# A change to a kernel

A Trainium2 kernel in Tile. Each change is traced through the code before it is run; then its result is given, and at the end why.

## The inputs

From the reference program:

~~~python
D_MODEL = 1024
BATCH = 1
SEQ = 256
DEPTH = 2
GRID_W = 64
CTX_LEN = 256
N_MIXERS = 3
N_POOL_LAYERS = len(range(0, DEPTH, N_MIXERS))
N_DIFF_LAYERS = len(range(1, DEPTH, N_MIXERS))
N_NAT_LAYERS = len(range(2, DEPTH, N_MIXERS))
D_FF = ((8 * D_MODEL // 3 + 255) // 256) * 256
N_MOD = 9
POOL_WINDOWS = (2, 4, 8, 16)
POOL_GROUPS = len(POOL_WINDOWS)
POOL_GW = D_MODEL // POOL_GROUPS
DIFF_HEADS = 8
DIFF_HD = D_MODEL // DIFF_HEADS // 2
NAT_HEADS = 16
NAT_HD = D_MODEL // NAT_HEADS
NAT_WIN_ROWS = 8
NAT_WIN_COLS = 16
ROPE_THETA = 10000.0
Q_BLOCK = 128
NORM_EPS = 1e-6
HEAD_DIM = 64
N_A_LAYERS = DEPTH // 2
N_B_LAYERS = DEPTH - N_A_LAYERS
MEM_LEN = 256
MEM_HEADS = 4
MEM_W = MEM_HEADS * HEAD_DIM
RWKV_HEADS = (D_MODEL - MEM_W) // HEAD_DIM
RWKV_W = RWKV_HEADS * HEAD_DIM
DECAY_LORA = 64
AAA_LORA = 64
GATE_LORA = 128
RWKV_SHIFT_W = 3 * RWKV_W + DECAY_LORA + AAA_LORA + GATE_LORA
A_IN_W = RWKV_SHIFT_W + MEM_W
DIL_GROUP_HEADS = 4
BLOCK = 128
def setup_inputs(seed=0):
    out = dict(first_inputs(seed))
    for name, value in second_inputs(seed + 1).items():
        if name != "x":
            out[name + "_2"] = value
    return out
def setup_inputs(seed=0):
    import zlib
    import numpy as np
    out = dict(_drawn_inputs(seed))
    spreads = {}
    factors = {'ffn_pre_norm_2': 4.526,
     'mix_norm_2': 3.098,
     'ffn_post_norm_2': 5.571,
     'mem_norm_2': 8.0,
     'mem_q_norm_2': 8.0,
     'mem_k_norm_2': 8.0,
     'a_w_up_2': 4.593,
     'a_a0_2': 3.288,
     'a_kk_scale_2': 51.008,
     'a_k_a_2': 5.88,
     'a_lnx_g_2': 26.386,
     'a_lnx_b_2': 53.551,
     'b_q_norm_2': 8.0,
     'kv_norm_2': 8.0,
     'kv_k_norm_2': 8.0,
     'rel_bias_2': 12.093}
    for name, (base, spread) in spreads.items():
        noise = np.random.default_rng([zlib.crc32(name.encode()), seed]).standard_normal(out[name].shape)
        drawn = base * np.exp(spread * noise) if base else spread * noise
        out[name] = __import__('jax').numpy.asarray(drawn.astype(out[name].dtype))
    for name, factor in factors.items():
        out[name] = (out[name] * factor).astype(out[name].dtype)
    return out
~~~

## The kernel

This version passes the check below. Parts that the changes do not touch are left out, as marked.

~~~python
import math
from contextlib import ExitStack
import concourse.bass as bass
import concourse.tile as tile
from concourse import mybir
from concourse._compat import with_exitstack
F32 = mybir.dt.float32
F32R = mybir.dt.float32r
I32 = mybir.dt.int32
U8 = mybir.dt.uint8
AF = mybir.ActivationFunctionType
ALU = mybir.AluOpType
AX = mybir.AxisListType
PSUM = bass.MemoryType.PSUM
DRAM = bass.MemoryType.DRAM
D = 1024
NC = 8
T = 256
FF = 2816
HALF = 11
EPS = 1e-6
LNX_EPS = 64e-5
LAM_INIT = 0.8 - 0.6 * math.exp(-0.3)
CONSTS = {1: [("perm", 128), ("cos", 256), ("sin", 256)],
          2: [("blk", 128), ("blk2", 2), ("smask", 256), ("gmask", 128), ("xmask", 128), ("eye", 64), ("hsel", 128)]}
NCONST = {i: sum(w for _, w in c) for i, c in CONSTS.items()}
MAGIC = 0x5F3759DF
# ... lines 28 to 34 stand in the diff
        self.drp = self.pool("drp", 1, space=DRAM)
        self.rawp, self.whp, self.wlp = self.pool("rawp", 2), self.pool("whp", 3), self.pool("wlp", 3)
        nc = self.nc
        self.ones = self.cst.tile([128, 128], F32, name="ones")
        nc.vector.memset(self.ones, 1.0)
        self.magic = self.cst.tile([128, 1], I32, name="magic")
# ... lines 41 to 57 stand in the diff
        o = 0
        for n, w in CONSTS[i]:
            setattr(self, n, t[:, o:o + w])
            o += w
        if i == 2:
            self.levels = self.page(U8, name="levels", n=12 * 128, role="lv")
            for j in range(3):
                p = self.page(name="lvf", role="x")
                self.nc.sync.dma_start(out=p, in_=self.a["levels"][:, j * 512:j * 512 + 512])
                self.nc.scalar.copy(out=self.levels[:, j * 512:j * 512 + 512], in_=p)
    def load_first(self):
# ... lines 69 to 71 left out
        self.ident = self.cst.tile([128, 128], F32, name="ident")
        nc.sync.dma_start(out=self.ident, in_=self.a["ident"])
    def page(self, dt=F32, name="pg", n=512, role=None):
        role = role or ("g" if n > 272 else "hp")
        return self.pages[role].tile([128, n], dt, tag=role, name=name)
    def bank(self, name, role="s", n=512):
        pool, tag = self.banks[role]
        return pool.tile([128, n], F32, tag=tag, name=name)
    def mm(self, name):
        return self.bank(name, "m")
    def ms(self, name):
        return self.bank(name, "s")
    def sm(self, shape, name="sm", tag=None):
        return self.smp.tile(shape, F32, tag=tag or name, name=name)
    def wblk(self, src, n):
        nc = self.nc
        raw = self.rawp.tile([128, 2048], F32, tag="raw", name="raw")
        nc.sync.dma_start(out=raw[:, :n], in_=src)
        hi = self.whp.tile([128, 2048], F32R, tag="hi", name="whi")
        lo = self.wlp.tile([128, 2048], F32R, tag="lo", name="wlo")
        h = n // 2
        for s in (slice(0, h), slice(h, n)):
            nc.scalar.copy(out=hi[:, s], in_=raw[:, s])
            nc.vector.tensor_sub(lo[:, s], raw[:, s], hi[:, s].bitcast(F32))
        return hi, lo
    def mac3(self, out, wh, wl, xh, xl, start, stop):
        mmul = self.nc.tensor.matmul
        mmul(out, lhsT=wh, rhs=xh, start=start, stop=False)
        mmul(out, lhsT=wh, rhs=xl, start=False, stop=False)
        mmul(out, lhsT=wl, rhs=xh, start=False, stop=stop)
    def split(self, hi, lo, x):
        self.nc.scalar.copy(out=hi, in_=x)
        self.nc.vector.tensor_sub(lo, x, hi.bitcast(F32))
# ... lines 105 to 107 left out
    def rsqrt(self, out, v, n, tag="rs"):
        nc = self.nc
        y = self.sm([128, n], tag + "_y")
        u = self.sm([128, n], tag + "_u")
        vi, yi = v.bitcast(I32), y.bitcast(I32)
        nc.vector.tensor_scalar(out=yi, in0=vi, scalar1=1, scalar2=None, op0=ALU.logical_shift_right)
        nc.vector.tensor_sub(yi, self.magic.to_broadcast([128, n]), yi)
        for i in range(3):
# ... lines 116 to 118 left out
            nc.vector.scalar_tensor_tensor(out=o, in0=u, scalar=1.5, in1=y, op0=ALU.add, op1=ALU.mult)
    def stats(self, x, bc=True):
        nc = self.nc
        acc = self.page(name="acc", n=256, role="st")
        for k in range(NC):
            if k == 0:
                nc.scalar.square(out=acc, in_=x[k])
            else:
                q = self.page(name="sq", n=256, role="st")
                nc.scalar.square(out=q, in_=x[k])
                nc.vector.tensor_add(acc, acc, q)
        ps = self.ms("ssp")
        for t in range(2):
            nc.tensor.matmul(ps[:, t:t + 1], lhsT=acc[:, t * 128:(t + 1) * 128], rhs=self.ones[:, 0:1], start=True, stop=True)
        v = self.sm([128, 2], "st_v")
        nc.vector.tensor_scalar(out=v, in0=ps[:, 0:2], scalar1=1.0 / D, scalar2=EPS, op0=ALU.mult, op1=ALU.add)
        r = self.sm([128, 2], "st_r")
        self.rsqrt(r, v, 2)
        if not bc:
            return r, None
        dg = self.page(name="dg", n=256, role="st")
        for t in range(2):
            nc.vector.tensor_scalar(out=dg[:, t * 128:(t + 1) * 128], in0=self.ident, scalar1=r[:, t:t + 1], scalar2=None, op0=ALU.mult)
        pb = self.ms("rbp")
        nc.tensor.matmul(pb[:, 0:T], lhsT=self.ones, rhs=dg, start=True, stop=True)
        rb = self.page(name="rb", n=256, role="st")
        nc.scalar.copy(out=rb, in_=pb[:, 0:T])
        return r, rb
# ... lines 147 to 159 left out
        for g, ps in ((0, pg), (1, pu)):
# ... lines 161 to 166 left out
        nc.scalar.copy(out=gh[:, sl], in_=sg[:, :n])
        nc.vector.tensor_sub(gl[:, sl], sg[:, :n], gh[:, sl].bitcast(F32))
    def ffn_first(self, s, x, w_in, w_out, gm, streams, post, lead=2, tail=2, fill=(), early=0):
# ... lines 170 to 172 left out
        parts = [slice(c, c + T) for c in streams]
# ... lines 174 to 221 left out
    def ada_setup(self):
# ... lines 223 to 225 left out
        self.sc = self.cst.tile([128, NC, 32], F32, name="sc")
# ... lines 227 to 229 left out
    def ada_steps(self, l, r, pools=()):
# ... lines 231 to 233 left out
        def step(k):
# ... lines 235 to 240 left out
                nc.tensor.matmul(box["ps"][32 * j:32 * j + 32, :], lhsT=self.sc[:, k, :], rhs=raw[:, j * 512:(j + 1) * 512],
                                 start=k == 0, stop=k == NC - 1, tile_position=(0, 32 * j))
            if k == NC - 1:
# ... lines 244 to 246 left out
                pt = self.ms("adt")
# ... lines 248 to 255 left out
    def vec(self, name, i=0, n=1):
        o = VEC[name] + i
        return self.vecs[:, o:o + n]
# ... lines 259 to 296 left out
    def diff_attention(self, s, xh, xl, norm1, wqkv, wo, gate):
# ... lines 298 to 300 left out
        dl = self.vec("diff_lam", 0, 4)
# ... lines 302 to 312 left out
        def rope(out, ps):
            x = self.page(name="rx", n=256, role="qt")
            nc.scalar.copy(out=x, in_=ps)
            pr = self.mm("prot")
# ... lines 317 to 321 left out
        def fm(ps, w, e, sl):
            for k in range(NC):
                c = slice(k * 256 + e * 128, k * 256 + e * 128 + 128)
                self.mac3(ps, w[0][:, c], w[1][:, c], xh[k][:, sl], xl[k][:, sl], k == 0, k == NC - 1)
# ... lines 326 to 331 left out
        for b in range(4):
            q, kt, v = {}, {}, {}
            wk = self.wblk(wqkv[4 + b], 2048)
            wq = self.wblk(wqkv[b], 2048)
# ... lines 336 to 361 left out
            po = self.bank("po", "a")
            l = self.sm([128, 4, 2], "al")
            for e in range(2):
                for t in range(2):
                    n = e * 2 + t
                    mx = self.sm([128, 2], "amx")
                    ex = []
                    for j in range(2):
                        ps = self.bank("psc", "a")
                        pr = slice(64 * j, 64 * j + 64)
# ... lines 372 to 382 left out
                    pt = self.bank("pat", "a")
# ... lines 384 to 390 left out
            ss = self.sm([128, 4], "ass")
# ... lines 392 to 405 left out
            pt = self.bank("pot", "a")
# ... lines 407 to 420 left out
    def first_block(self, s, loads):
# ... lines 422 to 427 left out
        st = {}
# ... lines 429 to 443 left out
        def parts():
            return [self.page(F32R, "xh", role="x") for _ in range(NC)], [self.page(F32R, "xl", role="x") for _ in range(NC)]
        def post(i):
            st[i] = self.stats([t[i] for t in s])
        for l in range(2):
# ... lines 449 to 469 left out
            else:
                x = parts()
                norm = mod_norm(1, 1, 3, x, "A11")
                norm(0)
                self.stage("att", dict(a=4), oh=8, pr=8, at=6, qt=8, hp=5)
# ... lines 475 to 477 left out
                x = parts()
                self.ffn_first(s, (mod_norm(1, 2, 6, x, "A12"), *x), w_in(1, 1), w_out(1, 1), (1, 8), (0,), post)
        for k in range(NC):
            nc.vector.scalar_tensor_tensor(out=s[k][0], in0=s[k][0], scalar=self.vec("final_g", k), in1=st[0][1], op0=ALU.mult, op1=ALU.mult)
    def gained(self, s, gain):
        out = []
        for k in range(NC):
            p = self.page(F32R, "xg", role="x")
            self.scaled_split(p[:, 0:T], p[:, T:2 * T], s[k], gain(k))
            out.append((p[:, 0:T], p[:, T:2 * T]))
        return out
    def fm(self, ps, w, e, x, n=NC, wc=256):
        for k in range(n):
            c = slice(k * wc + e * 128, k * wc + e * 128 + 128)
            self.mac3(ps, w[0][:, c], w[1][:, c], *x[k], k == 0, k == n - 1)
    def tm(self, ps, w, t, x):
        for k in range(NC):
            c = slice(k * 256, k * 256 + 256)
            xt = [q[:, t * 128:t * 128 + 128] for q in x[k]]
            self.mac3(ps, *xt, w[0][:, c], w[1][:, c], k == 0, k == NC - 1)
    def ffn_second(self, s, gain, w_in, w_out, before=None):
        nc = self.nc
        x = self.gained(s, gain)
        rb = self.stats(s)[1]
        g = []
        for j in range(2 * HALF):
            w = self.wblk(w_in[j], 2048)
            pg, pu = self.mm("pg_"), self.bank("pu_", "f")
            self.fm(pg[:, :T], w, 0, x)
            self.fm(pu[:, :T], w, 1, x)
# ... lines 508 to 513 left out
            g.append((p[:, 0:T], p[:, T:2 * T]))
            self.split(*g[j], m)
        for d in range(NC):
            ps = self.mm("py")
            for half in range(2):
                w = self.wblk(w_out[half * NC + d], HALF * 128)
                for k in range(HALF):
                    c = slice(k * 128, k * 128 + 128)
                    self.mac3(ps[:, :T], w[0][:, c], w[1][:, c], *g[half * HALF + k], half == 0 and k == 0, half == 1 and k == HALF - 1)
            nc.vector.scalar_tensor_tensor(out=s[d], in0=ps[:, :T], scalar=0.5, in1=s[d], op0=ALU.mult, op1=ALU.add)
    def head_kv(self, x, r, w, nb, role):
        nc = self.nc
        ks, vs = [], []
        for b in range(2 * nb):
            wb = self.wblk(w[b], 2048)
            ps = self.mm("pkv")
# ... lines 530 to 534 left out
            if b >= nb:
                vs.append(o)
                continue
            sq = self.page(name="kvs")
            nc.scalar.square(out=sq, in_=o)
            ss = self.sm([128, 8], "kss")
            nc.vector.reduce_sum(ss, sq.rearrange("p (h d) -> p h d", d=64), axis=AX.X)
            nc.vector.tensor_scalar(out=ss, in0=ss, scalar1=1.0 / 64, scalar2=EPS, op0=ALU.mult, op1=ALU.add)
            self.rsqrt(ss, ss, 8, "rh")
            nc.vector.tensor_tensor(out=o.rearrange("p (h d) -> p h d", d=64), in0=o.rearrange("p (h d) -> p h d", d=64),
                                    in1=ss.rearrange("p (h o) -> p h o", o=1).to_broadcast([128, 8, 64]), op=ALU.mult)
            pt = self.ms("pkt")
            for e in range(2):
                for t in range(2):
                    nc.tensor.transpose(pt[:, e * T + t * 128:e * T + t * 128 + 128], o[:, t * T + e * 128:t * T + e * 128 + 128], self.ident)
            kt = self.page(name="kvt", role=role)
# ... lines 551 to 561 stand in the diff
        return q
    def query_scale(self, ss, r, n, name):
        nc = self.nc
        v = self.sm([128, 2, n], name + "v")
        f = v.rearrange("p t n -> p (t n)")
        if r is None:
            nc.vector.tensor_scalar(out=v, in0=ss, scalar1=1.0 / 64, scalar2=EPS, op0=ALU.mult, op1=ALU.add)
            self.rsqrt(f, f, 2 * n, name)
            nc.vector.tensor_scalar(out=f, in0=f, scalar1=0.125, scalar2=None, op0=ALU.mult)
            return v
        rr = self.sm([128, 2], "qrr")
        nc.vector.tensor_tensor(out=rr, in0=r, in1=r, op=ALU.mult)
        for t in range(2):
            nc.vector.tensor_scalar(out=v[:, t, :], in0=ss[:, t, :], scalar1=rr[:, t:t + 1], scalar2=1.0 / 64, op0=ALU.mult, op1=ALU.mult)
        nc.vector.tensor_scalar(out=v, in0=v, scalar1=EPS, scalar2=None, op0=ALU.add)
        self.rsqrt(f, f, 2 * n, name)
        for t in range(2):
            nc.vector.tensor_scalar(out=v[:, t, :], in0=v[:, t, :], scalar1=r[:, t:t + 1], scalar2=0.125, op0=ALU.mult, op1=ALU.mult)
        return v
    def attend_out(self, po, l, out, role):
        nc = self.nc
        rl = self.sm([128, 8], "rl")
        nc.vector.reciprocal(rl, l)
        o = self.page(name="ao", role=role)
        nc.vector.tensor_tensor(out=o.rearrange("p (h d) -> p h d", d=64), in0=po.rearrange("p (h d) -> p h d", d=64),
                                in1=rl.rearrange("p (h o) -> p h o", o=1).to_broadcast([128, 8, 64]), op=ALU.mult)
        pt = self.ms("aot")
        for e in range(2):
            for t in range(2):
                nc.tensor.transpose(pt[:, e * T + t * 128:e * T + t * 128 + 128], o[:, t * T + e * 128:t * T + e * 128 + 128], self.ident)
        for e in range(2):
            self.split(*out[e], pt[:, e * T:e * T + T])
    def mem_attention(self, q, sc, kv, out, role, bank):
        nc = self.nc
        kt, v = kv[0][0], kv[1][0]
        po = self.ms("mpo")
        l = self.sm([128, 8], "ml")
        for h in range(4):
            pr = slice(64 * (h % 2), 64 * (h % 2) + 64)
            ps = self.bank("mps", bank)
            for t in range(2):
                nc.tensor.matmul(ps[:, t * T:t * T + T], lhsT=q[h // 2][pr, t * 128:t * 128 + 128], rhs=kt[pr, (h // 2) * T:(h // 2) * T + T], start=True, stop=True)
            mx = self.sm([128, 2], "mmx")
            nc.vector.reduce_max(mx, ps.rearrange("p (t k) -> p t k", t=2), axis=AX.X)
            nc.vector.scalar_tensor_tensor(out=mx, in0=mx, scalar=-1.0, in1=sc[:, :, h], op0=ALU.mult, op1=ALU.mult)
            ex = self.page(name="mex", role=role)
            for t in range(2):
                nc.scalar.activation(out=ex[:, t * T:t * T + T], in_=ps[:, t * T:t * T + T], func=AF.Exp, bias=mx[:, t:t + 1], scale=sc[:, t, h:h + 1], accum_out=l[:, t * 4 + h:t * 4 + h + 1])
            pt = self.bank("mpt", bank)
            for m in range(2):
                for t in range(2):
                    nc.tensor.transpose(pt[:, m * T + t * 128:m * T + t * 128 + 128], ex[:, t * T + m * 128:t * T + m * 128 + 128], self.ident)
            et = self.page(name="met", role=role)
            nc.scalar.copy(out=et, in_=pt)
            for t in range(2):
                o = po[:, (t * 4 + h) * 64:(t * 4 + h) * 64 + 64]
                for m in range(2):
                    nc.tensor.matmul(o, lhsT=et[:, m * T + t * 128:m * T + t * 128 + 128], rhs=v[:, m * T + h * 64:m * T + h * 64 + 64], start=m == 0, stop=m == 1)
        self.attend_out(po, l, out, role)
    def project_out(self, s, w, y, n):
        nc = self.nc
        for b in range(4):
            wb = self.wblk(w[b], n * 256)
            for e in range(2):
                ps = self.mm("pwo")
                self.fm(ps[:, :T], wb, e, y, n)
                d = 2 * b + e
                nc.vector.tensor_tensor(out=s[d], in0=ps[:, :T], in1=s[d], op=ALU.add)
    def rwkv_mix(self, s, kv):
        nc, a = self.nc, self.a
        def parts(n):
            p = [self.page(F32R, "ym", role="x") for _ in range(n)]
            return [(t[:, 0:T], t[:, T:2 * T]) for t in p]
        rb = self.stats(s)[1]
        x = []
        for k in range(NC):
            h = self.page(name="h", n=256)
            nc.vector.scalar_tensor_tensor(out=h, in0=s[k], scalar=self.vec("mix_norm", k), in1=rb, op0=ALU.mult, op1=ALU.mult)
            p = self.page(F32R, "xg", role="x")
            x.append((p[:, 0:T], p[:, T:2 * T]))
            self.split(*x[k], h)
        lora = [self.page(name="lora", role="lora") for _ in range(3)]
# ... lines 644 to 694 left out
        wq = self.wblk(w_in[10], 2048)
        ssq = self.ms("ssq")
        sq3 = ssq[:, 0:8].rearrange("p (t n) -> p t n", t=2)
        gain = self.query_gain("mem_q_norm", "mem_k_norm", 0)
        qz = [self.query(project(20 + e, wq)[:, :T], gain, sq3, e, "pj") for e in range(2)]
        sc = self.query_scale(sq3, None, 4, "mq")
        ym = parts(2)
# ... lines 702 to 706 left out
    def rwkv_pair(self, c, k0, r0, v0, wa, gl, wa0, up, bd, ar, y):
        nc = self.nc
        mm = nc.tensor.matmul
# ... lines 710 to 712 left out
        tmp = lambda name, n=256, role="tm": self.page(name=name, n=n, role=role)
        hp = lambda name, role: v4(tmp(name, 256, role))
        wide = lambda name, role: v4(tmp(name, 512, role))
        bc = lambda m, w=64: m.rearrange("p (o i) -> p o i", o=1).to_broadcast([128, 4, w])
# ... lines 717 to 723 left out
        sq = tmp("ksq")
        nc.scalar.square(out=sq, in_=kk)
        ks = self.ms("ssk")
# ... lines 727 to 731 left out
        pt = self.ms("rnt")
# ... lines 733 to 735 left out
        nc.scalar.copy(out=rt[0:2, :], in_=pt[0:2, 0:T])
# ... lines 737 to 742 left out
        cs, aa = sg[:, 0:T], sg[:, T:2 * T]
# ... lines 744 to 779 left out
        X, TQ, QT = wide("X", "xq"), wide("TQ", "tq"), wide("QT", "xq")
        tt(out=X, in0=v4(px), in1=bc(self.xmask, 128), op=ALU.mult)
        nc.scalar.copy(out=TQ, in_=bc(self.ident, 128))
        nc.scalar.copy(out=QT, in_=bc(self.ident, 128))
# ... lines 784 to 788 left out
        n1, bt, m2, n2, kt, vt = (hp(n, "sc") for n in ("n1", "bt", "m2", "n2", "kt", "vt"))
        tt(out=q4(n1), in0=rb, in1=g4(1), op=ALU.mult)
        nc.scalar.copy(out=q4(bt), in_=tb)
# ... lines 792 to 794 left out
        nc.scalar.copy(out=q4(kt), in_=tk)
# ... lines 796 to 799 left out
        nc.scalar.copy(out=vt, in_=v4(pv[:, 0:T]))
# ... lines 801 to 806 left out
        for lv in range(1, 6):
# ... lines 808 to 823 left out
        pw, py = self.bank("pw", "cw"), self.bank("py", "cy")
        W, U, Y, S = (lambda n, p=p, o=o: p[:, o + n * 64:o + n * 64 + 64] for p in (pw, py) for o in (0, T))
        TT = lambda h, n: TQ[h, n, h]
        yt, ysum = hp("yt", "yt"), self.sm([128, 4], "ysu")
        sm = lambda name, n=4: self.sm([128, n], name)
        st = None
        for n in range(4):
            for h in H:
                if st is not None:
                    mm(W(n)[h], lhsT=A(h, n), rhs=st[h], start=True, stop=False)
                mm(W(n)[h], lhsT=M2(h, n), rhs=V(h, n), start=st is None, stop=True)
            w = self.sm([128, 64], "rw")
            nc.vector.tensor_copy(w, W(n))
            for h in H:
                mm(U(n)[h], lhsT=TT(h, n), rhs=w[h], start=True, stop=True)
            u = self.sm([128, 64], "ru")
            nc.vector.tensor_copy(u, U(n))
            if n < 3:
                for h in H:
                    mm(S(n)[h], lhsT=BT(h, n), rhs=u[h], start=True, stop=False)
                    mm(S(n)[h], lhsT=KT(h, n), rhs=V(h, n), start=False, stop=True)
                ns = self.sm([128, 64], "rs")
                if st is None:
                    nc.vector.tensor_scalar(out=ns, in0=S(n), scalar1=pc[:, n:n + 1], scalar2=None, op0=ALU.mult)
                else:
                    sp = self.sm([128, 64], "rsp")
                    nc.scalar.mul(out=sp, in_=st, mul=pc[:, n:n + 1])
                    stt(out=ns, in0=S(n), scalar=pc[:, n:n + 1], in1=sp, op0=ALU.mult, op1=ALU.add)
            for h in H:
                mm(Y(n)[h], lhsT=N1(h, n), rhs=u[h], start=True, stop=False)
                if st is not None:
                    mm(Y(n)[h], lhsT=R(h, n), rhs=st[h], start=False, stop=False)
                mm(Y(n)[h], lhsT=N2(h, n), rhs=V(h, n), start=False, stop=True)
            nc.scalar.activation(out=yt[:, n], in_=Y(n), func=AF.Identity, accum_out=ysum[:, n:n + 1])
            st = ns
        mean, var = sm("ymn"), sm("yvr")
        nc.vector.tensor_scalar(out=mean, in0=ysum, scalar1=-1.0 / 64, scalar2=None, op0=ALU.mult)
        sq = hp("ysq", "yt")
        for n in range(4):
            nc.scalar.activation(out=sq[:, n], in_=yt[:, n], func=AF.Square, bias=mean[:, n:n + 1], accum_out=var[:, n:n + 1])
        nc.vector.tensor_scalar(out=var, in0=var, scalar1=1.0 / 64, scalar2=LNX_EPS, op0=ALU.mult, op1=ALU.add)
        self.rsqrt(var, var, 4, "rv")
        for n in range(4):
            nc.vector.tensor_scalar(out=yt[:, n], in0=yt[:, n], scalar1=mean[:, n:n + 1], scalar2=var[:, n:n + 1], op0=ALU.add, op1=ALU.mult)
        pf = self.bank("pyf", "cy")
        for n in range(4):
            for h in H:
                mm(pf[h, n * 64:n * 64 + 64], lhsT=yt[h, n, :], rhs=self.ident[h, h], start=True, stop=True)
        mm(pf[:, T:2 * T], lhsT=up(6 + c), rhs=gl, start=True, stop=True)
        o = self.page(name="yo", n=256, role="y")
        nc.scalar.activation(out=o, in_=pf[:, 0:T], func=AF.Identity, scale=self.vec("a_lnx_g", c), bias=self.vec("a_lnx_b", c))
        tt(out=o, in0=o, in1=bv, op=ALU.add)
        tt(out=o, in0=o, in1=pf[:, T:2 * T], op=ALU.mult)
        y[c] = o
    def memory_kv(self, l):
        nc = self.nc
        ms = [self.page(name="mem") for _ in range(4)]
        for i in range(4):
            nc.sync.dma_start(out=ms[i], in_=self.a["mem"][:, 2 * i:2 * i + 2, :])
        mk = [ms[k // 2][:, (k % 2) * T:(k % 2) * T + T] for k in range(NC)]
        x = self.gained(mk, lambda k: self.vec("mem_norm", l * 8 + k))
        r, _ = self.stats(mk, bc=False)
        return self.head_kv(x, r, self.a["mem_w_kv"][l], 1, "mkv")
    def query_gain(self, q, k, l):
        g = self.sm([128, 1], "qg")
        self.nc.vector.tensor_tensor(out=g, in0=self.vec(q, l), in1=self.vec(k, l), op=ALU.mult)
        return g
    def shared_kv(self, s):
        x = self.gained(s, lambda k: self.vec("kv_norm", k))
        r, _ = self.stats(s, bc=False)
        return self.head_kv(x, r, self.a["kv_w"], 3, "dkv")
    def bias_setup(self):
# ... lines 896 to 898 left out
        rel = self.sm([32, 12], "rel")
        ok = self.page(name="okm", n=384)
        ng = self.page(name="ngm", n=384)
        nc.sync.dma_start(out=oh[0:32, :], in_=a["onehot"])
        nc.sync.dma_start(out=rel, in_=a["rel_bias"])
        nc.sync.dma_start(out=ok[0:12, 0:L], in_=a["okm"])
        nc.sync.dma_start(out=ng[0:12, 0:L], in_=a["ngm"])
        ps = self.ms("pbias")
        nc.tensor.matmul(ps[0:12, 0:384], lhsT=rel, rhs=oh[0:32, 0:384], start=True, stop=True)
        nc.vector.tensor_tensor(out=ok[0:12, 0:L], in0=ps[0:12, 0:L], in1=ok[0:12, 0:L], op=ALU.mult)
# ... lines 909 to 969 stand in the diff
            p = [self.page(F32R, "ym", role=role) for _ in range(n)]
            return [(t[:, 0:T], t[:, T:2 * T]) for t in p]
# ... lines 972 to 978 stand in the diff
        pre(0)
# ... lines 980 to 999 stand in the diff
    NV += _w
@with_exitstack
def model_kernel(ctx, tc, a, out):
    nc = tc.nc
    with tc.manual_schedule(engines={mybir.EngineType.SP}):
        c = Core(ctx, tc, a)
# ... lines 1006 to 1012 stand in the diff
        s = [t[0] for t in s]
        c.second_block(s)
        for k in range(NC):
            nc.sync.dma_start(out=out[:, k, :], in_=s[k])
        c.close()
def _layout(i):
    import numpy as np
    def cols(v):
        return np.ascontiguousarray(v.reshape(-1, 128).T)
    def blocks(w, n=256):
        k, m = w.shape
        return np.ascontiguousarray(w.reshape(k // 128, 128, m // n, n).transpose(2, 1, 0, 3).reshape(m // n, 128, -1))
    def pairs(w):
        return np.ascontiguousarray(w.reshape(8, 128, 2, 22, 128).transpose(3, 1, 0, 2, 4).reshape(22, 128, 2048))
    def halves(w):
        return np.ascontiguousarray(w.reshape(2, 11, 128, 8, 128).transpose(0, 3, 2, 1, 4).reshape(16, 128, 1408))
    def fmaj(x):
        return np.ascontiguousarray(x.reshape(256, 8, 128).transpose(2, 1, 0))
    i = {k: np.asarray(v) for k, v in i.items()}
    z64 = np.zeros((64, 4), np.float32)
    dup = lambda v: np.ascontiguousarray(np.concatenate([v, v], axis=-1).reshape(-1, 128).T)
    v = {"diff_lam": np.concatenate([i["diff_lam"][0].T, z64])}
    for n in ("norm_g", "ada_b", "pool_scale", "final_g", "diff_subln_g"):
        v[n] = cols(i[n])
    for n in ("ffn_pre_norm", "mix_norm", "ffn_post_norm", "mem_norm", "kv_norm", "a_shift_mu", "a_w0", "a_a0",
# ... lines 1038 to 1041 left out
    o = {"vecs": np.ascontiguousarray(np.concatenate([v[n] for n, _ in VECS], axis=1))}
    o["x"], o["ctx"], o["mem"] = fmaj(i["x"]), fmaj(i["ctx"]), fmaj(i["mem_2"])
    o["cc"] = np.ascontiguousarray(np.stack([i["c"].reshape(8, 128), i["c_ctx"].reshape(8, 128)], axis=2).transpose(1, 0, 2))
    o["ada_w"] = np.ascontiguousarray(i["ada_w"])
    o["ffn_w_in"] = np.stack([pairs(w) for w in i["ffn_w_in"].reshape(4, 1024, 5632)])
    o["ffn_w_out"] = np.stack([halves(w) for w in i["ffn_w_out"].reshape(4, 2816, 1024)])
    for n in ("pre", "post"):
        o[n + "_w_in"] = np.stack([pairs(w) for w in i[f"ffn_{n}_w_in_2"]])
        o[n + "_w_out"] = np.stack([halves(w) for w in i[f"ffn_{n}_w_out_2"]])
    o["pool_w"] = np.ascontiguousarray(i["pool_w"][0].reshape(4, 2, 128, 256).transpose(2, 0, 1, 3).reshape(128, 2048))
# ... lines 1052 to 1058 stand in the diff
def _constants():
    import numpy as np
    f = np.float32
    o = {}
    c = {}
    o["ident"] = np.eye(128, dtype=f)
    p = np.arange(128)
    c["blk"] = (p[:, None] // 64 == p[None] // 64).astype(f)
    c["blk2"] = (p[:, None] // 64 == np.arange(2)[None]).astype(f)
# ... lines 1068 to 1080 left out
    c["smask"] = np.repeat((t % 64 != 0).astype(f)[None], 128, axis=0)
    s, u = np.arange(64)[:, None], np.arange(64)[None]
    two = lambda m: np.concatenate([m, m]).astype(f)
    c["gmask"] = np.concatenate([two(s < u), two(s <= u)], axis=1)
# ... lines 1085 to 1087 left out
    o["levels"] = np.ascontiguousarray(np.concatenate([m.T for m in low] + low, axis=1).astype(f))
# ... lines 1089 to 1092 left out
    for k, names in CONSTS.items():
        o[f"consts{k}"] = np.ascontiguousarray(np.concatenate([c[n] for n, _ in names], axis=1))
    bands = []
    for w in (2, 4, 8, 16):
        lo, hi = np.clip(t - w // 2, 0, 255), np.clip(t - w // 2 + w - 1, 0, 255)
        m = np.where((t[:, None] >= lo) & (t[:, None] <= hi), f(1) / (hi - lo + 1).astype(f), f(0)) - np.eye(256, dtype=f)
        bands.append(m.reshape(2, 128, 256).transpose(1, 0, 2).reshape(128, 512))
    o["band"] = np.ascontiguousarray(np.concatenate(bands, axis=1).astype(f))
# ... lines 1101 to 1105 left out
    ok = np.stack([(dist >= 0) & (dist % n == 0) & (dist // n <= 128) for n in (1, 4, 16) for _ in range(4)])
# ... lines 1107 to 1109 left out
def kernel(**inputs):
# ... lines 1111 to 1121 left out
    return _np.ascontiguousarray(got.transpose(2, 1, 0).reshape(1, T, D))
~~~

## The check

Each version is built for the chip and then run in the instruction-level simulator with its race detector on. The run must end, and the outputs must be finite and agree with the reference within bounds. A version can fail by a data race, a semaphore race, a deadlock, NaN or inf, wrong values, a read of memory that it has not written, or a refusal by the build. The simulator fills memory that was never written with NaN and refuses most reads of bytes that still belong to an earlier tile. Tile gives a tile its slot at its first write; tiles of one tag take their slots in the order in which the code first writes them, while other ready work may be reordered; a deadlock over slots is found when the kernel is built. The race detector takes semaphore waits and drains, with what follows from them, as order. Queue order serves between TensorE's matmuls and transposes, except in the row-tile case below; on another engine it does not order a compute instruction's write after an earlier compute instruction's read, whatever the distance. It also counts as data races, when nothing orders them, two engines on one PSUM bank and 32-partition quadrant, reads included; two matmuls from different row tiles of one tiling mode into one bank and quadrant; and two Pool instructions in which different Q7 cores both read or both write the same 16 partitions, the cores being counted from each operand's start partition. A wait on an engine's compute instruction covers its earlier compute instructions. Most reads of SBUF or PSUM bytes last written under another tensor's name are refused, padding included.

## Change 1, to the kernel above

~~~diff
--- before.py
+++ after.py
@@ -28,7 +28,7 @@
 class Core:
     def __init__(self, ctx, tc, a):
         self.tc, self.nc, self.a = tc, tc.nc, a
-        self.ctx, self.scopes, self.pages, self.banks = ctx, [None, None], {}, {}
+        self.ctx, self.scopes, self.pages, self.banks = ctx, [None] * 3, {}, {}
         self.cst = self.pool("cst", 1)
         self.res = self.pool("res", 1)
         self.smp = self.pool("smp", 2)
@@ -41,17 +41,18 @@
         nc.vector.memset(self.magic, MAGIC)
     def pool(self, name, bufs, ctx=None, **k):
         return (ctx or self.ctx).enter_context(self.tc.tile_pool(name=name, bufs=bufs, **k))
-    def stage(self, name, banks, base=False, **bufs):
-        for n in (1, 0) if base else (1,):
+    def stage(self, name, banks, level=2, **bufs):
+        for n in range(2, level - 1, -1):
             if self.scopes[n] is not None:
                 self.scopes[n].close()
                 self.scopes[n] = None
-        sc = self.scopes[0 if base else 1] = ExitStack()
+        sc = self.scopes[level] = ExitStack()
         self.pages.update({r: self.pool(r + name, b, sc) for r, b in bufs.items()})
         self.banks.update({r: (self.pool("m" + r + name, b, sc, space=PSUM), r) for r, b in banks.items()})
     def close(self):
-        for n in (1, 0):
-            self.scopes[n].close()
+        for n in range(2, -1, -1):
+            if self.scopes[n] is not None:
+                self.scopes[n].close()
     def load_consts(self, i):
         t = self.page(name="consts", n=NCONST[i], role="cs")
         self.nc.sync.dma_start(out=t, in_=self.a[f"consts{i}"])
@@ -551,11 +552,11 @@
             nc.scalar.copy(out=kt, in_=pt)
             ks.append(kt)
         return ks, vs
-    def query(self, ps, gain, ss, i, role):
+    def query(self, ps, gain, ss, i, role, tmp=None):
         nc = self.nc
         q = self.page(name="qz", n=256, role=role)
         nc.scalar.mul(out=q, in_=ps, mul=gain)
-        sq = self.page(name="qs", n=256)
+        sq = self.page(name="qs", n=256, role=tmp)
         nc.scalar.square(out=sq, in_=ps)
         for t in range(2):
             nc.tensor.matmul(ss[:, t, 2 * i:2 * i + 2], lhsT=sq[:, t * 128:t * 128 + 128], rhs=self.blk2, start=True, stop=True)
@@ -909,61 +910,128 @@
         nc.vector.tensor_tensor(out=ok[0:12, 0:L], in0=ok[0:12, 0:L], in1=ng[0:12, 0:L], op=ALU.add)
         self.skew = self.drp.tile([12, 128, L], F32, name="skew")
         nc.sync.dma_start(out=self.skew, in_=ok[0:12, 0:L].rearrange("p (o l) -> p o l", o=1).to_broadcast([12, 128, L]))
-    def dil_mix(self, s, kv, mkv, y):
+    def bias_pages(self):
+        flat = self.skew.rearrange("h c l -> (h c l)")
+        bt = [self.page(name="bt", n=768, role="bt") for _ in range(4)]
+        for h in range(12):
+            o = h * 128 * 383 + 127
+            src = flat[o:o + 128 * 382].rearrange("(p c) -> p c", c=382)[:, 0:T]
+            self.nc.sync.dma_start(out=bt[h % 4][:, h // 4 * T:h // 4 * T + T], in_=src)
+        return bt
+    def dil_mix(self, s, kv, mkv, bt, x, r):
         nc, a = self.nc, self.a
-        x = self.gained(s, lambda k: self.vec("mix_norm", 8 + k))
-        r, _ = self.stats(s, bc=False)
-        ssq = self.ms("ssd")
-        s3 = ssq[:, 0:32].rearrange("p (t n) -> p t n", t=2)
         gd = self.query_gain("b_q_norm", "kv_k_norm", 0)
         gm = self.query_gain("mem_q_norm", "mem_k_norm", 1)
-        q = []
-        for b in range(4):
-            w = self.wblk(a["b_w_q"][b], 2048)
-            for e in range(2):
+        q, sc = {}, {}
+        def queries(chunks, gain):
+            n = len(chunks)
+            v = self.sm([128, 2, 2 * n], f"dqv{chunks[0]}")
+            for i, c in enumerate(chunks):
+                b, e = divmod(QORDER.index(c), 2)
+                if e == 0:
+                    wq[0] = self.wblk(a["b_w_q"][b], 2048)
                 ps = self.mm("pbq")
-                self.fm(ps[:, :T], w, e, x)
-                q.append(self.query(ps[:, :T], gd if b < 3 else gm, s3, 2 * b + e, "q"))
-        sc = self.query_scale(s3, r, 16, "dq")
-        po = self.ms("dpo")
-        l = self.sm([128, 8], "dl")
-        flat = self.skew.rearrange("h c l -> (h c l)")
-        for hh in range(4):
-            bt = [self.page(name="bt", n=256, role="bt") for _ in range(3)]
-            for g in range(3):
-                h = 4 * g + hh
-                o = h * 128 * 383 + 127
-                src = flat[o:o + 128 * 382].rearrange("(p c) -> p c", c=382)[:, 0:256]
-                nc.sync.dma_start(out=bt[g], in_=src)
+                self.fm(ps[:, :T], wq[0], e, x)
+                ss = ps[:, T:T + 4].rearrange("p (t h) -> p t h", t=2)
+                q[c] = self.query(ps[:, :T], gain, ss, 0, "q", "qs")
+                nc.vector.tensor_copy(v[:, :, 2 * i:2 * i + 2], ss)
+            w = self.query_scale(v, r, 2 * n, f"dq{chunks[0]}")
+            for i, c in enumerate(chunks):
+                sc[c] = w[:, :, 2 * i:2 * i + 2]
+        wq = [None]
+        def out(p, po, l, y):
+            rl = self.sm([128, 4], "rl")
+            nc.vector.reciprocal(rl, l)
+            o = self.page(name="ao", n=256, role="ao")
+            nc.vector.tensor_tensor(out=o.rearrange("p (t h d) -> p h t d", h=2, d=64), in0=po[:, 0:T].rearrange("p (h t d) -> p h t d", t=2, d=64),
+                                    in1=rl.rearrange("p (h t o) -> p h t o", t=2, o=1).to_broadcast([128, 2, 2, 64]), op=ALU.mult)
+            pt = self.bank("aot", "pt")
+            for t in range(2):
+                nc.tensor.transpose(pt[:, t * 128:t * 128 + 128], o[:, t * 128:t * 128 + 128], self.ident)
+            self.split(*y, pt[:, 0:T])
+        def dilated(p, y):
+            po = self.bank("dpo", "po")
+            l = self.sm([128, 4], "dl")
             for t in range(2):
                 n = 128 * (t + 1)
-                ex = [self.page(name="dx", n=256, role="dx") for _ in range(3)]
-                mx = self.sm([128, 3], "dmx")
+                ps = [self.bank("dps", "d", 1024) for _ in range(2)]
                 for g in range(3):
-                    c, pr = g * 2 + hh // 2, slice(64 * (hh % 2), 64 * (hh % 2) + 64)
-                    ps = self.bank("dps", "f")
-                    nc.tensor.matmul(ps[:, 0:n], lhsT=q[c][pr, t * 128:t * 128 + 128], rhs=kv[0][g][pr, (hh // 2) * T:(hh // 2) * T + n], start=True, stop=True)
-                    h = 4 * g + hh
-                    nc.vector.scalar_tensor_tensor(out=ex[g][:, 0:n], in0=ps[:, 0:n], scalar=sc[:, t, h:h + 1], in1=bt[g][:, 256 - n:256], op0=ALU.mult, op1=ALU.add)
-                    nc.vector.reduce_max(mx[:, g:g + 1], ex[g][:, 0:n], axis=AX.X)
-                m1 = self.sm([128, 1], "dm1")
-                nc.vector.reduce_max(m1, mx, axis=AX.X)
-                nc.vector.tensor_scalar(out=m1, in0=m1, scalar1=-1.0, scalar2=None, op0=ALU.mult)
-                lg = self.sm([128, 3], "dlg")
-                for g in range(3):
-                    nc.scalar.activation(out=ex[g][:, 0:n], in_=ex[g][:, 0:n], func=AF.Exp, bias=m1, accum_out=lg[:, g:g + 1])
-                nc.vector.reduce_sum(l[:, t * 4 + hh:t * 4 + hh + 1], lg, axis=AX.X)
-                o = po[:, (t * 4 + hh) * 64:(t * 4 + hh) * 64 + 64]
-                for m in range(t + 1):
-                    pt = self.bank("dpt", "f")
+                    for i in range(2):
+                        pr = slice(64 * i, 64 * i + 64)
+                        nc.tensor.matmul(ps[i][:, g * n:g * n + n], lhsT=q[2 * g + p][pr, t * 128:t * 128 + 128], rhs=kv[0][g][pr, p * T:p * T + n], start=True, stop=True)
+                for i in range(2):
+                    ex = self.page(name="dx", n=1024, role="dx")
                     for g in range(3):
-                        nc.tensor.transpose(pt[:, g * 128:g * 128 + 128], ex[g][:, m * 128:m * 128 + 128], self.ident)
-                    et = self.page(name="det")
-                    nc.scalar.copy(out=et[:, 0:384], in_=pt[:, 0:384])
-                    for g in range(3):
-                        nc.tensor.matmul(o, lhsT=et[:, g * 128:g * 128 + 128], rhs=kv[1][g][:, m * T + hh * 64:m * T + hh * 64 + 64], start=m == 0 and g == 0, stop=m == t and g == 2)
-        self.attend_out(po, l, y[0:2], "g")
-        self.mem_attention(q[6:8], sc[:, :, 12:16], mkv, y[2:4], "g", "m")
+                        nc.vector.scalar_tensor_tensor(out=ex[:, g * n:g * n + n], in0=ps[i][:, g * n:g * n + n], scalar=sc[2 * g + p][:, t, i:i + 1],
+                                                       in1=bt[2 * p + i][:, g * T + T - n:g * T + T], op0=ALU.mult, op1=ALU.add)
+                    m1 = self.sm([128, 1], "dm1")
+                    nc.vector.reduce_max(m1, ex[:, 0:3 * n], axis=AX.X)
+                    nc.vector.tensor_scalar(out=m1, in0=m1, scalar1=-1.0, scalar2=None, op0=ALU.mult)
+                    nc.scalar.activation(out=ex[:, 0:3 * n], in_=ex[:, 0:3 * n], func=AF.Exp, bias=m1, accum_out=l[:, 2 * i + t:2 * i + t + 1])
+                    et = self.page(name="det", n=1024, role="dt")
+                    for c in range(0, 3 * n, 512):
+                        e = min(c + 512, 3 * n)
+                        pt = self.bank("dpt", "pt")
+                        for j in range(c, e, 128):
+                            nc.tensor.transpose(pt[:, j - c:j - c + 128], ex[:, j:j + 128], self.ident)
+                        nc.scalar.copy(out=et[:, c:e], in_=pt[:, 0:e - c])
+                    o = po[:, (2 * i + t) * 64:(2 * i + t) * 64 + 64]
+                    for g in (2, 1, 0):
+                        for m in range(t + 1):
+                            nc.tensor.matmul(o, lhsT=et[:, g * n + m * 128:g * n + m * 128 + 128], rhs=kv[1][g][:, m * T + (2 * p + i) * 64:m * T + (2 * p + i) * 64 + 64],
+                                             start=m == 0 and g == 2, stop=m == t and g == 0)
+            out(p, po, l, y)
+        def memory(p, y):
+            self.mem_pair(p, q[6 + p], sc[6 + p], mkv, ("d", 1024), "pt", "po", ("dx", "dt"), lambda po, l: out(p, po, l, y))
+        y = [self.page(F32R, "ym", role="ym") for _ in range(4)]
+        y = [(t[:, 0:T], t[:, T:2 * T]) for t in y]
+        queries([0, 2, 4], gd)
+        dilated(0, y[0])
+        queries([1, 3, 5], gd)
+        queries([6, 7], gm)
+        dilated(1, y[1])
+        memory(0, y[2])
+        memory(1, y[3])
+        wo = [self.wblk(a["b_w_out"][i], 2048) for i in range(2)]
+        for ks in ((0, 1, 2), (3,)):
+            for d in range(NC):
+                w = wo[d // 4]
+                ps = self.mm("pwo")
+                for k in ks:
+                    c = (d // 2 % 2) * 1024 + k * 256 + (d % 2) * 128
+                    self.mac3(ps[:, :T], w[0][:, c:c + 128], w[1][:, c:c + 128], *y[k], k == ks[0], k == ks[-1])
+                nc.vector.tensor_tensor(out=s[d], in0=ps[:, :T], in1=s[d], op=ALU.add)
+    def mem_pair(self, p, q, sc, kv, d, pt, po, roles, out):
+        nc = self.nc
+        kt, v = kv[0][0], kv[1][0]
+        ps = [self.bank("mps", *d) for _ in range(2)]
+        po = self.bank("mpo", po)
+        l = self.sm([128, 4], "ml")
+        for t in range(2):
+            for i in range(2):
+                pr = slice(64 * i, 64 * i + 64)
+                nc.tensor.matmul(ps[i][:, t * T:t * T + T], lhsT=q[pr, t * 128:t * 128 + 128], rhs=kt[pr, p * T:p * T + T], start=True, stop=True)
+        mx = self.sm([128, 4], "mmx")
+        for i in range(2):
+            nc.vector.reduce_max(mx[:, 2 * i:2 * i + 2], ps[i][:, 0:512].rearrange("p (t k) -> p t k", t=2), axis=AX.X)
+        m3 = mx.rearrange("p (i t) -> p i t", t=2)
+        nc.vector.scalar_tensor_tensor(out=m3, in0=m3, scalar=-1.0, in1=sc.rearrange("p t i -> p i t"), op0=ALU.mult, op1=ALU.mult)
+        for i in range(2):
+            ex = self.page(name="mex", n=1024, role=roles[0])
+            for t in range(2):
+                n, c = 2 * i + t, slice(t * T, t * T + T)
+                nc.scalar.activation(out=ex[:, c], in_=ps[i][:, c], func=AF.Exp, bias=mx[:, n:n + 1], scale=sc[:, t, i:i + 1], accum_out=l[:, n:n + 1])
+            tp = self.bank("mpt", pt)
+            for n in range(4):
+                nc.tensor.transpose(tp[:, n * 128:n * 128 + 128], ex[:, n * 128:n * 128 + 128], self.ident)
+            et = self.page(name="met", n=1024, role=roles[1])
+            nc.scalar.copy(out=et[:, 0:512], in_=tp)
+            for t in range(2):
+                for m in range(2):
+                    h = 2 * p + i
+                    nc.tensor.matmul(po[:, (2 * i + t) * 64:(2 * i + t) * 64 + 64], lhsT=et[:, (2 * t + m) * 128:(2 * t + m) * 128 + 128],
+                                     rhs=v[:, m * T + h * 64:m * T + h * 64 + 64], start=m == 0, stop=m == 1)
+        out(po, l)
     def second_block(self, s):
         a = self.a
         def parts(n, role):
@@ -972,7 +1040,7 @@
         g = lambda n, l: lambda k: self.vec(n, l * 8 + k)
         pre = lambda l: self.ffn_second(s, g("ffn_pre_norm", l), a["pre_w_in"][l], a["pre_w_out"][l])
         post = lambda l: self.ffn_second(s, g("ffn_post_norm", l), a["post_w_in"][l], a["post_w_out"][l])
-        self.stage("2", {}, base=True, x=8, st=5, mkv=2, cs=1, lv=1)
+        self.stage("2", {}, level=0, x=8, st=5, mkv=2, cs=1, lv=1)
         self.load_consts(2)
         self.stage("ffn3", dict(m=2, s=2, f=4), g=28, hp=6)
         mkv = self.memory_kv(0)
@@ -980,20 +1048,25 @@
         self.stage("rwkv", dict(m=1, s=1, g=1, l=2, cw=1, cy=1), hp=2, y=6, lora=3, yt=3, sg=1, pj=12, tm=10, tq=3, xq=4, z=2, sc=19, bd=1)
         y = self.rwkv_mix(s, mkv)
         self.project_out(s, a["a_w_out"], y, 8)
-        self.stage("ffn4", dict(m=2, s=2, f=4), hp=6, g=25, dkv=6, q=8, bt=4, dx=6)
+        self.stage("dil", dict(m=2), level=1, dkv=6, bt=4)
+        self.stage("ffn4", dict(s=2, f=4), hp=6, g=25)
         self.bias_setup()
+        bt = self.bias_pages()
         post(0)
         kv = self.shared_kv(s)
         mkv = self.memory_kv(1)
         pre(1)
-        y = parts(4, "g")
-        self.dil_mix(s, kv, mkv, y)
-        self.project_out(s, a["b_w_out"], y, 4)
+        x = self.gained(s, lambda k: self.vec("mix_norm", 8 + k))
+        r, _ = self.stats(s, bc=False)
+        self.stage("mix", dict(d=2, pt=1, po=1), q=8, qs=2, dx=4, dt=2, ao=2, ym=4)
+        self.dil_mix(s, kv, mkv, bt, x, r)
+        self.stage("ffn5", dict(s=2, f=4), hp=6, g=28)
         post(1)
 VECS = [("norm_g", 48), ("ada_b", 144), ("pool_scale", 8), ("final_g", 8), ("diff_subln_g", 1), ("diff_lam", 4),
         ("ffn_pre_norm", 16), ("mix_norm", 16), ("ffn_post_norm", 16), ("mem_norm", 16), ("kv_norm", 8),
         ("mem_q_norm", 2), ("mem_k_norm", 2), ("b_q_norm", 1), ("kv_k_norm", 1), ("a_shift_mu", 20),
         ("a_w0", 6), ("a_a0", 6), ("a_kk_scale", 6), ("a_k_a", 6), ("a_r_k", 6), ("a_lnx_g", 6), ("a_lnx_b", 6)]
+QORDER = (0, 2, 4, 1, 3, 5, 6, 7)
 VEC, NV = {}, 0
 for _n, _w in VECS:
     VEC[_n] = NV
@@ -1006,7 +1079,7 @@
         c.ada_setup()
         c.load_first()
         sx = c.res.tile([128, NC, T], F32, name="sx")
-        c.stage("1", dict(m=2, s=2), base=True, x=16, st=7, cs=1)
+        c.stage("1", dict(m=2, s=2), level=0, x=16, st=7, cs=1)
         sc = c.pool("sctx", 1, c.scopes[0]).tile([128, NC, T], F32, name="sc")
         s = [(sx[:, k, :], sc[:, k, :]) for k in range(NC)]
         c.first_block(s, [lambda: nc.sync.dma_start(out=sx, in_=a["x"]), lambda: nc.sync.dma_start(out=sc, in_=a["ctx"])])
@@ -1052,7 +1125,9 @@
     o["diff_w_qkv"], o["diff_w_o"] = blocks(i["diff_w_qkv"][0]), blocks(i["diff_w_o"][0])
     o["mem_w_kv"] = np.stack([blocks(w) for w in i["mem_w_kv_2"]])
     o["a_w_in"], o["a_w_out"] = blocks(i["a_w_in_2"][0]), blocks(i["a_w_out_2"][0])
-    o["b_w_q"], o["b_w_out"], o["kv_w"] = blocks(i["b_w_q_2"][0]), blocks(i["b_w_out_2"][0]), blocks(i["kv_w_2"])
+    wq = i["b_w_q_2"][0].reshape(1024, 8, 128)
+    o["b_w_q"], o["kv_w"] = blocks(np.concatenate([wq[:, c] for c in QORDER], axis=1)), blocks(i["kv_w_2"])
+    o["b_w_out"] = np.ascontiguousarray(blocks(i["b_w_out_2"][0]).reshape(2, 2, 128, 1024).transpose(0, 2, 1, 3).reshape(2, 128, 2048))
     o["lora"] = np.ascontiguousarray(np.concatenate([np.concatenate([i["a_w_up_2"][0], i["a_a_up_2"][0]]), i["a_g_up_2"][0]], axis=1))
     o["rel_bias"] = np.ascontiguousarray(i["rel_bias_2"])
     return o
~~~

### Trace

1. Hunks in order.
 - `scopes` grows to three levels; `stage` takes `level`, and `close` skips empty scopes.
 - `query` gets `tmp`, the role of its square page.
 - `bias_pages` is new: four `bt` pages of 768 columns, filled by 12 DMAs from `skew`.
 - `dil_mix` is rewritten: queries in `QORDER`, score tiles of 1024 columns in tag `d`, tags `pt` and `po`, pages `dx`, `dt`, `ao`, `ym`, and its own output projection.
 - `mem_pair` is new.
 - `second_block` has the stages `dil` (level 1), `ffn4`, `mix`, `ffn5`.
 - `_layout` reorders `b_w_q` and packs `b_w_out` as [2,128,2048].

2. Scopes. `stage("dil", level=1)` closes levels 2 and 1 (the rwkv scope), then opens `m`, `dkv`, `bt`. `ffn4`, `mix` and `ffn5` each close level 2 only. Which pages must outlive `ffn4`? `x` and `mkv` are level 0, `kv` (`dkv`) and `bt` are level 1, and `r` is in `smp`. All survive. Calls that keep the default level write `scopes[2]`, and stage "2" with level 0 closes it. Omitted lines that might name `scopes[1]` cannot be judged.

3. PSUM. `ffn4`: m 2 + s 2 + f 4 = 8 banks. `mix`: m 2 + d 2 tiles of 4096 bytes = 4 + pt 1 + po 1 = 8. `ffn5`: 8. Is a closed role used in `mix`? `dil_mix` uses `mm`, `"d"`, `"pt"`, `"po"`; `query` and `query_scale` allocate no bank; both `gained` and `stats(s, bc=False)`, which needs `s`, come before the `mix` stage. Closed.

4. SBUF. The old `ffn4` held hp 6 + g 50 + dkv 12 + q 8 + bt 4 + dx 6 = 86 KiB above base. `ffn5` holds dkv 12 + bt 12 + hp 6 + g 56 = 86 KiB, the same. New `ffn4`: 80. `mix`: 24 + 8 + 2 + 16 + 8 + 2 + 8 = 68. In `smp`, three sets of small tags replace the `dq` set and `dmx`, `dlg`: about 1280 bytes against 896. The base total cannot be formed from the printed lines, but growth is about 0.4 KiB.

5. `bias_pages`. For h=0: o=127, into `bt[0][:, 0:256]`. h=5: `bt[1][:, 256:512]`. h=11: o=539391, end 588287, inside 12*128*383=588288. The reader takes `bt[2 * p + i][:, g * T + T - n:g * T + T]`, head 4g+2p+i, matching h%4 and h//4; the last n columns are the same as the old `256 - n:256`. Could the SP queue block for ever, as these DMAs now precede the weights of `post(0)`? They wait on the skew DMA, which waits on DVE work fed by loads already issued, and on rwkv pages whose users' loads are also earlier. No cycle.

6. Query order. Chunks 0,2,4 are positions 0,1,2: (b,e) = (0,0),(0,1),(1,0). Chunk 1 is position 3: (1,1), with `wq[0]` still block 1. Does that block survive `dilated(0)`? No `wblk` runs there. Chunks 3,5: (2,0),(2,1); 6,7: (3,0),(3,1). The host concatenates columns in the same `QORDER`.

7. `ss = ps[:, T:T + 4]` shares the bank with the projection. Its matmul has `start=True`: does it disturb the projection? By the Trainium skill's page on PSUM, `first_mm` clears bits, not data, over the bank, and the fm group has ended because `sq` reads it. The matmul waits for the square; ACT's earlier `mul` is covered by that wait. `tensor_copy(v...)` then takes [128,2,2] from the four written columns. The next t adds nothing to columns 256:258.

8. Scale. `query_scale(v, r, 6, "dq0")` allocates `dq0v`, not `dqv0`; the names do not collide. `sc[c]` is [128, t, head]; `sc[2 * g + p][:, t, i:i + 1]` is head 4g+2p+i. `dq0`, `dq1`, `dq6` have separate tags, so none is overwritten; `gd` and `gm` fill the two `qg` slots.

9. Scores. t=0, n=128: columns 0:384. t=1, n=256: 0:256, 256:512 in one bank, 512:768 in the second; no output crosses a bank. Row tiles: does i=0 share a bank with i=1? i=0 writes only `ps[0]`, i=1 only `ps[1]`, which are separate two-bank slots. At reuse the new write waits for the DVE reads of the old tile, which wait for its matmuls. DVE reading group 0 while PE writes group 1 of that bank is an ordered same-bank pair, kept by Tile's bank tracking.

10. Softmax and transpose. `reduce_max` runs over 3n written columns, `accum_out` into `l[:, 2i+t]`, four columns for four (i,t). t=1: c=0,e=512 gives four transposes; c=512,e=768 gives two. `et` block g*n+m*128 is keys m of group g. The PV matmuls start at g=2,m=0 and stop at g=0,m=t. Could another group's start fall inside an open group in `po`? The first matmul needs the last copied columns, so the whole group is ready at once, and later groups wait for later ACT copies into `et`. For t=1, g=2 needs the second copy, which follows the first on ACT. No interleaving path shows.

11. Slots `pt` (1) and `po` (1). `dpt` is freed by the ACT copy; `aot` comes after the last `dpt` in code and needs `po` complete, which needs only earlier `et` copies. The next pair's `dpt` follows `aot`'s release. `dx` 4 and `dt` 2 hold at most the pages in flight; `q` 8 holds eight chunks. No cycle over slots.

12. `out`. `po` column (2i+t)*64 is read as (h t d); `o` is written at t*128+h*64. Operands have partition plus three free dims (2,2,64). Is that legal? The Trainium skill's page on DVE operands gives `s3s3d3_tt` three 3-D patterns, and its SBUF page takes partitions through `num_active_channels`, so three free dims fit. Only one input is in PSUM. The transpose gives rows h*64+d, split into `y[p]`.

13. `mem_pair`. `mx` index 2i+t; `sc` is rearranged to (i t); `ex` block 2t+m, `et` likewise, values `m * T + h * 64` with h=2p+i. All 512 columns of `ps[i]`, `tp` and `ex` are written before they are read. The smaller `ml`, `mmx`, `rl` share tags with 8- or 2-wide forms, and slots take the maximum.

14. Projection. Host column j*1024+k*256+e*128 in block i; d=0: block 0, column 0; d=3: w 0, 1024+128; d=7: w 1, 1024+128. That equals block d//2, half d%2. Both `wo` fit in three hi/lo slots. Pass (0,1,2) starts at k=0 and stops at 2; pass (3,) starts and stops at k=3; each is added to `s[d]` once. `y` pages `ym` are read before `ffn5` closes `mix`.

15. Weighing. No step ends in a fault. The riskiest new accesses are the single-bank `po` groups, for which step 10 shows no interleaving path, and the two row tiles, closed by `ps[i]`. The remaining doubt is the unformed SBUF total and the omitted lines. The forecast is that this version passes.

Verdict before the run: it passes the check (chance of passing: 86 in 100).

### Result

The version passed the check.

## Why change 1 passed

A near version failed with a data race:

~~~text
PsumBankConflict: PSUM bank conflict (core 0): PE WRITE(dps_24423) and the earlier PE WRITE(dps_24423) both use PSUM bank 3, partitions 0-31, and nothing orders them: the earlier instruction is PE instruction #15725 and engine PE is only synchronized with PE instructions through #15702. PSUM collision: two Tensor Engine matmuls from different row tiles (stationary operands at SBUF partitions 64 and 0, tiling mode 64x128) write the same PSUM bank quadrant (partitions 0-127 and 0-127) without ordering. The PE array runs different row tiles of one tiling mode concurrently; on trn2 this is NRT error 1004 (PSUM_COLLISION) at 4 or more fp32 columns per matmul and silently wrong sums at 1-2 columns [cut]
~~~

From that version to this one (the hunks that bear on the fault; 2 others are left out):

~~~diff
--- before.py
+++ after.py
@@ -955,13 +955,13 @@
             for t in range(2):
                 n = 128 * (t + 1)
-                ps = self.bank("dps", "d", 1536)
+                ps = [self.bank("dps", "d", 1024) for _ in range(2)]
                 for g in range(3):
                     for i in range(2):
                         pr = slice(64 * i, 64 * i + 64)
-                        nc.tensor.matmul(ps[:, i * 768 + g * n:i * 768 + g * n + n], lhsT=q[2 * g + p][pr, t * 128:t * 128 + 128], rhs=kv[0][g][pr, p * T:p * T + n], start=True, stop=True)
+                        nc.tensor.matmul(ps[i][:, g * n:g * n + n], lhsT=q[2 * g + p][pr, t * 128:t * 128 + 128], rhs=kv[0][g][pr, p * T:p * T + n], start=True, stop=True)
                 for i in range(2):
                     ex = self.page(name="dx", n=1024, role="dx")
                     for g in range(3):
-                        nc.vector.scalar_tensor_tensor(out=ex[:, g * n:g * n + n], in0=ps[:, i * 768 + g * n:i * 768 + g * n + n], scalar=sc[2 * g + p][:, t, i:i + 1],
+                        nc.vector.scalar_tensor_tensor(out=ex[:, g * n:g * n + n], in0=ps[i][:, g * n:g * n + n], scalar=sc[2 * g + p][:, t, i:i + 1],
                                                        in1=bt[2 * p + i][:, g * T + T - n:g * T + T], op0=ALU.mult, op1=ALU.add)
                     m1 = self.sm([128, 1], "dm1")
@@ -1003,5 +1005,5 @@
         nc = self.nc
         kt, v = kv[0][0], kv[1][0]
-        ps = self.bank("mps", *d)
+        ps = [self.bank("mps", *d) for _ in range(2)]
         po = self.bank("mpo", po)
         l = self.sm([128, 4], "ml")
@@ -1009,23 +1011,25 @@
             for i in range(2):
                 pr = slice(64 * i, 64 * i + 64)
-                nc.tensor.matmul(ps[:, (2 * i + t) * T:(2 * i + t) * T + T], lhsT=q[pr, t * 128:t * 128 + 128], rhs=kt[pr, p * T:p * T + T], start=True, stop=True)
+                nc.tensor.matmul(ps[i][:, t * T:t * T + T], lhsT=q[pr, t * 128:t * 128 + 128], rhs=kt[pr, p * T:p * T + T], start=True, stop=True)
         mx = self.sm([128, 4], "mmx")
-        nc.vector.reduce_max(mx, ps[:, 0:1024].rearrange("p (n k) -> p n k", n=4), axis=AX.X)
+        for i in range(2):
+            nc.vector.reduce_max(mx[:, 2 * i:2 * i + 2], ps[i][:, 0:512].rearrange("p (t k) -> p t k", t=2), axis=AX.X)
         m3 = mx.rearrange("p (i t) -> p i t", t=2)
         nc.vector.scalar_tensor_tensor(out=m3, in0=m3, scalar=-1.0, in1=sc.rearrange("p t i -> p i t"), op0=ALU.mult, op1=ALU.mult)
-        ex = self.page(name="mex", n=1024, role=roles[0])
-        for n in range(4):
-            c = slice(n * T, n * T + T)
-            nc.scalar.activation(out=ex[:, c], in_=ps[:, c], func=AF.Exp, bias=mx[:, n:n + 1], scale=sc[:, n % 2, n // 2:n // 2 + 1], accum_out=l[:, n:n + 1])
-        pt = self.bank("mpt", *pt)
-        for n in range(8):
-            nc.tensor.transpose(pt[:, n * 128:n * 128 + 128], ex[:, n * 128:n * 128 + 128], self.ident)
-        et = self.page(name="met", n=1024, role=roles[1])
         for i in range(2):
-            nc.scalar.copy(out=et[:, i * 512:i * 512 + 512], in_=pt[:, i * 512:i * 512 + 512])
-        for n in range(4):
-            for m in range(2):
-                h = 2 * p + n // 2
-                nc.tensor.matmul(po[:, n * 64:n * 64 + 64], lhsT=et[:, (2 * n + m) * 128:(2 * n + m) * 128 + 128], rhs=v[:, m * T + h * 64:m * T + h * 64 + 64], start=m == 0, stop=m == 1)
+            ex = self.page(name="mex", n=1024, role=roles[0])
+            for t in range(2):
+                n, c = 2 * i + t, slice(t * T, t * T + T)
+                nc.scalar.activation(out=ex[:, c], in_=ps[i][:, c], func=AF.Exp, bias=mx[:, n:n + 1], scale=sc[:, t, i:i + 1], accum_out=l[:, n:n + 1])
+            tp = self.bank("mpt", pt)
+            for n in range(4):
+                nc.tensor.transpose(tp[:, n * 128:n * 128 + 128], ex[:, n * 128:n * 128 + 128], self.ident)
+            et = self.page(name="met", n=1024, role=roles[1])
+            nc.scalar.copy(out=et[:, 0:512], in_=tp)
+            for t in range(2):
+                for m in range(2):
+                    h = 2 * p + i
+                    nc.tensor.matmul(po[:, (2 * i + t) * 64:(2 * i + t) * 64 + 64], lhsT=et[:, (2 * t + m) * 128:(2 * t + m) * 128 + 128],
+                                     rhs=v[:, m * T + h * 64:m * T + h * 64 + 64], start=m == 0, stop=m == 1)
         out(po, l)
     def second_block(self, s):
@@ -1055,5 +1059,5 @@
         x = self.gained(s, lambda k: self.vec("mix_norm", 8 + k))
         r, _ = self.stats(s, bc=False)
-        self.stage("mix", dict(d=1, pt=1, po=1), q=8, qs=2, dx=4, dt=2, ao=2, ym=4)
+        self.stage("mix", dict(d=2, pt=1, po=1), q=8, qs=2, dx=4, dt=2, ao=2, ym=4)
         self.dil_mix(s, kv, mkv, bt, x, r)
         self.stage("ffn5", dict(s=2, f=4), hp=6, g=28)
~~~

The riskiest place is the pair of score matmuls with `pr = slice(64 * i, 64 * i + 64)`: their stationary operands start at partitions 0 and 64, so they are two row tiles of one tiling mode. The message states the rule, and the Trainium skill's PSUM page has it too: two such matmuls must not write one bank and quadrant without order, and queue order does not serve there.

The near version used one tile, `ps[:, i * 768 + g * n:i * 768 + g * n + n]`, of 1536 fp32, that is three banks. A bank holds 512 columns. For t=1, n=256, head 0's g=2 writes columns 512:768 and head 1's g=0 writes 768:1024, both in the tile's second bank. No other bank of the tile is written by both row tiles, so this is the reported pair; the message gives the tile `dps_24423` for both writes, bank 3 and operand partitions 64 and 0. At t=0 head 0 stays in 0:384, and head 1 takes 768:1152, so no bank is shared.

This version writes `ps[i][:, g * n:g * n + n]` into separate tiles of 1024 columns, two whole banks each. Row tile 0 reaches only `ps[0]`, row tile 64 only `ps[1]`. A tile's reuse waits for the DVE readers of the old scores, which follow its matmuls. In `mem_pair`, head i likewise keeps to `ps[i][:, 0:512]`. The two tiles take four banks, which with m 2, pt 1 and po 1 makes eight.

On a chip. No chip run of this version is shown, and a pass in the simulator leaves that open.

The trace in hindsight. The forecast was right. Step 9 decided it: `i=0 writes only ps[0], i=1 only ps[1]`, each on whole banks, and step 3's sum of eight banks shows that the split fits. No step that bears on the verdict is shown false. Step 13 calls `mmx` smaller, but the new form has 4 columns against 2 in `mem_attention`; the slot takes the larger, so nothing follows from it. Step 4 left the SBUF total open and step 2 left unseen lines that might name `scopes[1]`; the pass settles both for this build. Step 5's judgement about the SP queue and step 10's about interleaving in `po` rested partly on how the instructions are scheduled; the pass shows no deadlock and no wrong values in the version run.

To carry over. When score matmuls of two heads take their operands from partitions 0 and 64, compute the bank of every output slice for each loop size and check that the two row tiles never share a bank and quadrant without order between them; a head offset that is not a multiple of 512 fp32 columns, such as 768, makes a shared bank possible.
